# A change to a kernel

A Trainium2 kernel in raw Bass. Each change is traced through the code before it is run; then its result is given, and at the end why.

## The inputs

From the reference program:

~~~python
D_MODEL = 1024
BATCH = 1
SEQ = 256
DEPTH = 2
DEC_BATCH = 8
DEC_SEQ = 1
PAST_LEN = 2048
PAGE_SIZE = 128
GLA_HEADS = 4
GLA_DK = D_MODEL // 2 // GLA_HEADS
GLA_DV = D_MODEL // GLA_HEADS
GLA_RANK = 16
GLA_NORMALIZER = 16.0
GLA_CHUNK = 64
ATT_HEADS = 16
ATT_KV_HEADS = 4
ATT_DH = D_MODEL // ATT_HEADS
IDX_HEADS = 8
IDX_DH = 64
TOPK_MAX = 256
ATT_QBLK = 32
N_BUCKETS = 32
MAX_DISTANCE = 128
N_EXPERTS = 64
TOP_K = 8
N_GROUPS = 8
TOPK_GROUPS = 4
EXPERT_FF = 256
SHARED_FF = 256
ROUTE_SCALE = 2.5
MOE_BLK = 128
EPS = 1e-6
N_GLA_LAYERS = (DEPTH + 1) // 2
N_DSA_LAYERS = DEPTH // 2
kernel_name = 'gla_dsa_moe_hybrid_step'
~~~

The reference program's inputs, by name, type and shape:

~~~text
x_prompt: float32 [1, 256, 1024]
x_sample: float32 [8, 1, 1024]
c_prompt: float32 [1, 1024]
c_sample: float32 [8, 1024]
state_gla: float32 [1, 8, 4, 128, 256]
cache_k: float32 [1, 160, 128, 4, 64]
cache_v: float32 [1, 160, 128, 4, 64]
cache_idx_k: float32 [1, 160, 128, 64]
page_table: int32 [8, 16]
rel_bias: float32 [32, 16]
w_ada: float32 [2, 1024, 6144]
b_ada: float32 [2, 6144]
norm_mix: float32 [2, 1024]
norm_ffn: float32 [2, 1024]
norm_final: float32 [1024]
gla_w_in: float32 [1, 1024, 3088]
gla_w_g2: float32 [1, 16, 512]
gla_b_g2: float32 [1, 512]
gla_gnorm: float32 [1, 256]
gla_w_out: float32 [1, 1024, 1024]
dsa_w_in: float32 [1, 1024, 2120]
dsa_idx_ln_g: float32 [1, 64]
dsa_idx_ln_b: float32 [1, 64]
dsa_w_out: float32 [1, 1024, 1024]
moe_w_router: float32 [2, 1024, 64]
moe_router_bias: float32 [2, 64]
moe_w_gate: float32 [2, 64, 1024, 256]
moe_w_up: float32 [2, 64, 1024, 256]
moe_w_down: float32 [2, 64, 256, 1024]
shared_w_gate: float32 [2, 1024, 256]
shared_w_up: float32 [2, 1024, 256]
shared_w_down: float32 [2, 256, 1024]
~~~

## The kernel

This version passes the check below. Parts that the changes do not touch are left out, as marked.

~~~python
from contextlib import ExitStack
import math
import numpy as np
import concourse.bass as bass
from concourse import mybir
from concourse.bass import IndirectOffsetOnAxis, ds
F32 = mybir.dt.float32
BF16 = mybir.dt.bfloat16
I32 = mybir.dt.int32
U32 = mybir.dt.uint32
ALU = mybir.AluOpType
ACT = mybir.ActivationFunctionType
AX = mybir.AxisListType.X
P = 128
# ... lines 15 to 33 left out
NEG = -1e30
GONE = -2e38
# ... lines 36 to 38 left out
for _name, _w in (("ident", 128), ("tri", 128), ("gmask", 128), ("slot", 64), ("fold", 9), ("gtri", 64),
                  ("valid", 3), ("pcol", 1), ("jcol", 1), ("iota", NOV), ("scanm", 256),
                  ("m16", 128), ("rev", 128), ("expand", 128), ("cau", 128), ("row", 1), ("kvsel", 4), ("ones", 1), ("ones1024", 128),
# ... lines 42 to 55 left out
def constants():
# ... lines 57 to 76 left out
    c["cau"][:] = np.where(f <= p, 0.0, NEG)
# ... lines 78 to 118 left out
def build(nc, ins, outs):
    ctx = ExitStack()
    with ctx:
# ... lines 122 to 124 left out
        def S(name):
            if name not in sems:
                sems[name] = ctx.enter_context(nc.semaphore(name))
            return sems[name]
# ... lines 129 to 143 left out
        PS = ctx.enter_context(nc.psum_tensor("PS", [P, 8, 512], F32))
        cst = sb("cst", [P, NCONST])
        K = {k: cst[:, o:o + w] for k, (o, w) in CONST.items()}
# ... lines 147 to 183 left out
        dv = Chain(dve, "dve_chain")
        ac = Chain(act, "act_chain")
        def bank(i, n=512):
# ... lines 187 to 250 left out
        after = [(it_sh[0][0] + i) % WS for i in range(1, WS)]
# ... lines 252 to 344 left out
        def pe_ada_rows(l, i, b=0):
# ... lines 346 to 351 left out
            elif n >= 1:
# ... lines 353 to 360 left out
        def pe_ada_fold(l, i, b=0, odd=0):
            n = 8 * l + i
            pe.wait_ge(S("mod_rows"), n + 1)
            if n >= 1:
                pe.wait_ge(S("mod_T"), n)
# ... lines 366 to 382 left out
        def pe_next_fold(i):
            pe.wait_ge(S("mod_rows"), 9 + i)
            if i:
                pe.wait_ge(S("mod_T"), 8 + i)
            for j in range(6):
                m = pe.matmul(PS[:, 3, P + 96 * i + 16 * j:P + 96 * i + 16 * j + 9], mrow[:, j * P:(j + 1) * P], K["fold"],
                              start=True, stop=True)
            m.then_inc(S("mod_fold"), 1)
        def act_next_rows(i):
            s, _ = it_ada[1][i]
            act.wait_ge(S(f"slot_used{s}"), prior[it_ada[1][i]] + 1)
            if i:
                act.wait_ge(S("mod_fold"), 8 + i)
            else:
                route_dve(act, 0, "biased")
            ac(act.copy(mrow[:, 0:512], bank(0)))
            act.copy(mrow[:, 512:768], PS[:, 2, 0:256]).then_inc(S("mod_rows"), 1)
        def dve_next(i):
            dve.wait_ge(S("mod_fold"), 9 + i)
            dve.tensor_tensor(modT2[:, 1, 6 * i:6 * i + 6, :], PS[:, 3, P + 96 * i:P + 96 * i + 96].rearrange("p (k c) -> p k c", c=16)[:, :, 0:9],
                              bc(bT[:, 48 + 6 * i:54 + 6 * i], 2, 9), ALU.add).then_inc(S("mod_T"), 1)
        def pe_ada(l, items):
            for i in items:
                pe_ada_rows(l, i)
                pe_ada_fold(l, i)
        def act_ada(l, items=range(8), b=0):
            if l and 0 in items:
                act.wait_ge(S("route_dve"), RD["mask"] + 1)
            for i in items:
                item = it_ada[l][i]
                n = 8 * l + i
                act.wait_ge(S(f"slot_used{item[0]}"), prior[item] + 1)
                if n >= 1:
                    act.wait_ge(S("mod_fold"), n)
                b = 3 * (i % 2) if l else b
                ac(act.copy(mrow[:, 0:512], bank(b)))
                act.copy(mrow[:, 512:768], PS[:, b + 1, 0:256]).then_inc(S("mod_rows"), 1)
        def dve_ada(l, items=range(8), b=0):
            for i in items:
                dve.wait_ge(S("mod_fold"), 8 * l + i + 1)
                dve.tensor_tensor(modT2[:, l, 6 * i:6 * i + 6, :],
# ... lines 424 to 430 stand in the diff
            return ring[:, it_ada[1][7][0], 0, 0:768].rearrange("p (a n) -> p a n", a=3)
        def pe_late_rows(i, b, b2=None):
            s, _ = it_ada[1][i]
            item_ready(pe, it_ada[1][i])
            for t in range(3):
                for kk in range(2):
                    for g in range(4):
                        m = pe.matmul(PS[32 * g:32 * g + 32, (b2 or b + 1) if t == 2 else b, 256 * (t % 2):256 * (t % 2) + 256],
                                      cT[:, 2 * g + kk, :], wide(s)[:, 2 * g + kk, 256 * t:256 * t + 256],
                                      start=(kk == 0), stop=(kk == 1), skip_group_check=True)
            m.then_inc(S("late_rows"), 1)
            pe.wait_ge(S("late_rows"), i - 3)
            if i < 7:
                pe.sem_inc(S(f"slot_used{s}"), 1)
        def act_late_rows(i, b, b2=None):
            act.wait_ge(S("late_rows"), i - 3)
            act.wait_ge(S("mod_fold"), 8 + i)
            ac(act.copy(late_rows(i)[:, 0:2, :].rearrange("p a n -> p a n"), bank(b).rearrange("p (a n) -> p a n", a=2)))
            act.copy(late_rows(i)[:, 2, :], PS[:, b2 or b + 1, 0:256]).then_inc(S("mod_rows"), 1)
        def pe_late_fold(i, b, c0):
            s, _ = it_ada[1][i]
            pe.wait_ge(S("mod_rows"), 9 + i)
            for j in range(6):
                m = pe.matmul(PS[:, b, c0 + 16 * j:c0 + 16 * j + 9], late_rows(i)[:, j // 2, P * (j % 2):P * (j % 2) + P], K["fold"],
                              start=True, stop=True)
            m.then_inc(S("mod_fold"), 1)
            if i == 7:
                pe.wait_ge(S("mod_fold"), 16)
                pe.sem_inc(S(f"slot_used{s}"), 1)
        def dve_late(i, b, c0):
            dve.wait_ge(S("mod_fold"), 9 + i)
            dve.tensor_tensor(modT2[:, 1, 6 * i:6 * i + 6, :], PS[:, b, c0:c0 + 96].rearrange("p (k c) -> p k c", c=16)[:, :, 0:9],
                              bc(bT[:, 48 + 6 * i:54 + 6 * i], 2, 9), ALU.add).then_inc(S("mod_T"), 1)
        norm_sq = arena[:, 0:KT * TOK].rearrange("p (k t) -> p k t", k=KT)
        XSQ = [0, 1, 9, 25, 33]
        COLS = [slice(0, P), slice(P, TOK)]
        def act_norm(n, sqbuf, b, between=None):
# ... lines 468 to 471 left out
            elif n:
# ... lines 473 to 597 left out
        def pe_gla():
# ... lines 599 to 607 left out
            pe.wait_ge(S("mod_T"), 5)
            for m_ in range(24):
# ... lines 610 to 614 left out
                elif m_ == 16:
                    pe.wait_ge(S("proj_dve"), 16)
                elif m_ >= 18:
# ... lines 618 to 637 left out
                if m_ == 15:
                    pe_ada_fold(0, 7, 4)
                    pe.wait_ge(S("mod_T"), 8)
# ... lines 641 to 645 left out
        def pe_gla_core(step):
# ... lines 647 to 651 left out
            elif step == 1:
# ... lines 653 to 657 left out
            elif step == 2:
# ... lines 659 to 663 left out
            elif step == 3:
# ... lines 665 to 671 left out
            elif step == 4:
                pe.wait_ge(S("gla_dve"), GD["kmask"] + 1)
                pe_updates(0)
            elif step == 5:
                pe_within(0)
            elif step == 6:
                pe_across(1)
            elif step == 7:
# ... lines 680 to 769 left out
        def dve_out_proj(n):
            if n == 0:
                dve.memset(hT[:, :, TOK:TP], 0.0)
            dve.wait_ge(S("mod_T"), 15 if n else 8)
# ... lines 774 to 1045 left out
        def pe_route(l):
            if l:
                pe_late_rows(7, 5)
# ... lines 1049 to 1062 left out
            if l:
                pe_late_fold(7, 7, 256)
# ... lines 1065 to 1124 left out
            if l == 0:
                pe_next_fold(3)
                pe.wait_ge(S("mod_T"), 12)
# ... lines 1128 to 1165 left out
        def pe_bank6(l, n):
            if n == 4:
                pe.wait_ge(S("over_sb"), l + 1)
            elif n in (2, 6, 8):
# ... lines 1170 to 1198 left out
        def pe_add_pair(l, m, par, parts):
# ... lines 1200 to 1202 left out
            elif 1 in parts:
# ... lines 1204 to 1209 left out
        def pe_body(l, i, n, h2, u, s, wsem, wval, over):
# ... lines 1211 to 1232 left out
            elif not over:
# ... lines 1234 to 1238 left out
            elif b == 0:
# ... lines 1240 to 1252 left out
            elif over:
                pe_turn_half(l, h2 + 1, 1, i + NE // 4, 1)
            elif not over and b == 0:
# ... lines 1256 to 1311 left out
        def dve_route(l):
# ... lines 1313 to 1322 left out
            if l:
                dve_late(7, 7, 256)
# ... lines 1325 to 1339 left out
            dv(dve.tensor_scalar(rank, rank, TOPG - 0.5, NEG, ALU.is_ge, ALU.mult))
# ... lines 1341 to 1344 left out
            for T in range(TT):
                ins_ = dve.match_replace(rep[:, T, :], top8[:, T, :], msk[:, T, :], GONE)
            dv(ins_)
            dv(dve.tensor_scalar(Mf, rep, GONE, None, ALU.is_equal))
# ... lines 1349 to 1430 left out
        def dve_experts(l):
            def body(i, n, h2, u, over):
# ... lines 1433 to 1451 left out
                if isinstance(n, int):
# ... lines 1453 to 1456 left out
                    elif n == 3:
# ... lines 1458 to 1607 left out
        sc, sw = X2[:, 0:384], X2[:, 384:768]
# ... lines 1609 to 1647 left out
        def sp_dsa():
# ... lines 1649 to 1658 left out
            sp.wait_ge(S("x_new"), 3)
            sp.wait_ge(S("mod_T"), 12)
            sp.dma_start(mrow[:, 0:NDSAC], ins["dsac"]).then_inc(S("dsa_in"), 16)
            sp.dma_start(digs, ins["dsai"]).then_inc(S("dsa_in"), 16)
            for g in range(4):
                sp.dma_start(relb4[32 * g:32 * g + 32, :], ins["rel_bias"]).then_inc(S("dsa_in"), 16)
            sp_ada(1, [4])
            sp.wait_ge(S("bias_out"), 16)
            pe_at(sp, "chunk")
            for h in range(0, AH, 4):
                src = bass.AP(bias_d.tensor, bias_d[h:h + 4].offset, [[1, P], [384, 4], [1, 256]])
                sp.dma_start(Mb_[:, h:h + 4, :], src).then_inc(S("Mb"), 16)
        def wide_a(s):
            return slot_flat(s)[:, 0:KT * 584].rearrange("p (k n) -> p k n", k=KT)
        def sp_dout(i):
            load_512(it_dout[i], ins["dsa_w_out"][0], 512 * i)
        def pool_keys():
            rows = ins["cache_idx_k"][0].rearrange("a (r t) d -> (a r) (t d)", t=16)
            pool.wait_ge(S("setup_taken"), 2)
            for b in range(DEC):
                if b == 6:
                    pool.wait_ge(S("x_new"), 3)
                pool.indirect_dma_start(out=raw[b // 2][:, b % 2, :], out_offset=None, in_=rows,
                                        in_offset=IndirectOffsetOnAxis(ap=prow[:, b:b + 1], axis=0)).then_inc(S("keys_in"), 16)
        def pool_rows():
            rows = [ins[n][0].rearrange("a t h d -> (a t) (h d)") for n in ("cache_k", "cache_v")]
            dve_at(pool, "idx")
            for dst, src, name, hold in ((Kg, rows[0], "kg_in", hold_k), (Vg, rows[1], "vg_in", hold_v)):
                pool.wait_ge(S(f"slot_used{hold[0]}"), hold[1])
                for h in range(2):
                    for b in range(DEC):
                        pool.indirect_dma_start(out=dst[:, h, b, :], out_offset=None, in_=src,
                                                in_offset=IndirectOffsetOnAxis(ap=phys[:, h, b:b + 1], axis=0)).then_inc(S(name), 16)
                    pool.wait_ge(S(name), 16 * DEC * (h + 1))
        TILES = [("ki", 0, 0)] + [("qi", 0, i) for i in range(4)]
# ... lines 1694 to 1700 stand in the diff
            s = item[0]
            if j in (0, 5, 11):
                item_ready(pe, item)
            if j == 1:
                pe.wait_ge(S("dproj_dve"), 1)
            elif j == 8:
                dve_at(pe, "S")
            elif j >= 9:
                pe.wait_ge(S("dproj_act"), j - 4)
            w = wide_a(s) if it == 0 else wide(s)
            for k in range(KT):
                if j == 0:
                    pe_chunk(2, k)
                if kind in ("q", "ki"):
                    for r in range(2):
                        c0 = 512 if kind == "ki" else 256 * r + 64 * g
                        m = pe.matmul(PS[64 * r:64 * r + 64, tile_bank(j), 0:TOK], w[:, k, c0:c0 + 64],
                                      hT[:, k, 0:TOK], start=(k == 0), stop=(k == KT - 1), skip_group_check=True)
                    continue
                c0 = P * g if kind == "qi" else 512 + P * g
                m = pe.matmul(PS[:, tile_bank(j), 0:TOK], w[:, k, c0:c0 + P], hT[:, k, 0:TOK], start=(k == 0), stop=(k == KT - 1))
            m.then_inc(S("dproj"), 1)
            if j in (10, 16):
                pe.wait_ge(S("dproj"), j + 1)
                pe.sem_inc(S(f"slot_used{s}"), 1)
        def pe_dsa():
            pe_warm(7)
            for j in range(5):
                pe_tile(j)
                if j == 1:
                    pe.matmul(PS[:, 5, 0:TOK], K["blk64"], kiT, start=True, stop=True).then_inc(S("dsa_pe"), 1)
                elif j == 2:
                    dve_at(pe, "ki_sq")
                    pe.matmul(PS[:, 5, 0:TOK], K["blk64"], dsq, start=True, stop=True).then_inc(S("dsa_pe"), 1)
            s = it_dsa[0][0]
# ... lines 1736 to 1740 left out
            pe.wait_ge(S("dproj_act"), 4)
# ... lines 1742 to 1762 left out
            def turn_keys(c):
                for u in range(4):
                    for t in range(4):
                        for o in range(2):
                            m = pe.matmul(PS[64 * o:64 * o + 64, 4 + u, t * P:(t + 1) * P], raw[u][:, o, 256 * c + 64 * t:256 * c + 64 * t + 64], K["ident"], start=(t == 0), stop=True, skip_group_check=True)
                m.then_inc(S("keys_T"), 1)
            def score_keys(c):
                pe.wait_ge(S("relu"), 5 + c)
                for u in range(4):
                    m = pe.matmul(PS[32 * u:32 * u + 32, c, :], Qidx[:, u, :], KTc[c % 2][:, u, :], start=True, stop=True, skip_group_check=True)
                m.then_inc(S("kscore"), 1)
            turn_keys(0)
            for h in range(4, IH):
                own_scores(h)
            for c in range(4):
                pe.wait_ge(S("keys_act"), 2 * c + 2)
                pe.wait_ge(S("keys_dve"), 2 * c + 2)
                if c < 3:
                    turn_keys(c + 1)
                score_keys(c)
            for u in range(4):
                m = pe.matmul(PS[32 * u:32 * u + 32, 4, 0:1], Qidx[:, u, :], kin2[:, u:u + 1], start=True, stop=True, skip_group_check=True)
            m.then_inc(S("dsa_pe"), 1)
            pe.wait_ge(S("keys_T"), 4)
            pe.sem_inc(S(f"slot_used{hold_raw[0]}"), 1)
            pe.wait_ge(S("krelu"), 5)
            for c in range(16):
                for o in range(2):
                    pe.matmul(PS[64 * o:64 * o + 64, 5, 0:P], Bm[:, 15 - c + 64 * o:79 - c + 64 * o], Rl[:, P * c:P * c + P],
                              start=(c == 0), stop=(c == 15), skip_group_check=True)
            for o in range(2):
                m = pe.matmul(PS[64 * o:64 * o + 64, 5, P:P + 1], Bm[:, 64 * o:64 * o + 64], rself, start=True, stop=True, skip_group_check=True)
            m.then_inc(S("dsa_pe"), 1)
            for j in range(5, 15):
                pe_tile(j)
                if j == 10:
# ... lines 1799 to 1809 stand in the diff
                    q = slice(32 * (b // 2), 32 * (b // 2) + 32)
                    m = pe.matmul(PS[:, b, 130 * h:130 * h + 130], OH2[q, b % 2, P * h:P * h + P], cumv[q, :], start=True, stop=True)
            m.then_inc(S("dsa_pe"), 1)
            def logits(it):
                T, kv = it // 4, it % 4
                if it >= 2:
                    pe.wait_ge(S("logit_sb"), it if T else it - 1)
                r = slice(64 * (kv % 2), 64 * (kv % 2) + 64)
                for g in range(4):
                    dst = PS[:, g // 2, 256 * (g % 2):256 * (g % 2) + 2 * P] if T else PS[:, it % 2, P * g:P * g + P]
                    pe.matmul(dst, qT[r, (kv // 2) * 4 + g, T * P:(T + 1) * P], kT[r, kv // 2, 0:P * (T + 1)],
                              start=(g % (2 if T else 4) == 0), stop=False, skip_group_check=True)
                if it == 0:
                    pe.wait_ge(S("Mb"), 64)
                if T:
                    for b in range(2):
                        m = pe.matmul(bank(b), K["rev"], Mb_[:, 4 * kv + 2 * b:4 * kv + 2 * b + 2, :], start=False, stop=True, skip_group_check=True)
                else:
                    m = pe.matmul(bank(it % 2), K["rev"], Mb_[:, 4 * kv:4 * kv + 4, P:2 * P], start=False, stop=True, skip_group_check=True)
                m.then_inc(S("asc"), 1)
            def turn_probs(it):
                T, b2 = it // 4, it % 2
                pe.wait_ge(S("probs"), it + 1)
                if it >= 2:
                    pe.wait_ge(S("p_T_sb"), it - 1)
                for st in range(T + 1):
                    for g in range(4):
                        m = pe.transpose(PS[:, 4 + 2 * b2 + st, g * P:(g + 1) * P], A2[it % 3][:, g, st * P:(st + 1) * P], K["ident"])
                m.then_inc(S("p_T"), 1)
            def mix_values(it):
                T, kv = it // 4, it % 4
                pe.wait_ge(S("p_T_sb"), it + 1)
                if it == 4:
                    pe.wait_ge(S("att_o_sb"), 1)
                for g in range(4):
                    ft = kv * 2 + g // 2
                    for st in range(T + 1):
                        m = pe.matmul(PS[64 * (g % 2):64 * (g % 2) + 64, 2 + ft // 4, (ft % 4) * P:(ft % 4 + 1) * P],
                                      vtk[:, st, kv * 64:(kv + 1) * 64], PTs[it % 2][:, st, g, :], start=(st == 0), stop=(st == T))
                m.then_inc(S("pv"), 1)
# ... lines 1850 to 1858 stand in the diff
                    pe.transpose(PS[:, 5, 256 * T + P * i:256 * T + P * i + P], vTt[:, i, T * P:(T + 1) * P], K["ident"])
                pe.transpose(PS[:, 6, 64 * T:64 * T + 64], kiT[0:64, T * P:(T + 1) * P], K["ident"][0:64, 0:64])
            for i in range(2):
                pe.transpose(PS[0:DEC, 7, P * i:P * i + P], kT[:, i, SEQ:TOK], K["ident"])
                pe.transpose(PS[0:DEC, 7, 256 + P * i:256 + P * i + P], vTt[:, i, SEQ:TOK], K["ident"])
            pe.transpose(PS[0:DEC, 6, 128:192], kiT[0:64, SEQ:TOK], K["ident"][0:64, 0:64]).then_inc(S("dsa_pe"), 1)
            for it in range(2, 11):
                if it < 8:
                    logits(it)
                if it == 8:
                    pe.wait_ge(S("logit_sb"), 8)
# ... lines 1870 to 1883 stand in the diff
            dve_at(pe, "oht")
            for h in range(2):
                for g in range(2):
                    m = pe.transpose(PS[:, 1, (2 * h + g) * P:(2 * h + g + 1) * P], OHt[:, h, 4 * g:4 * g + 4, :].rearrange("p b n -> p (b n)"), K["ident"])
            m.then_inc(S("dsa_pe"), 1)
            pe.wait_ge(S("kg_in"), 16 * 16)
            def turn_rows(b):
                if b >= 4:
                    pe.wait_ge(S("krow_sb"), b - 3)
                for Pq in range(2):
                    for h in range(2):
                        m = pe.transpose(PS[:, 4 + b % 4, (2 * Pq + h) * P:(2 * Pq + h + 1) * P], Kg[:, h, b, P * Pq:P * Pq + P], K["ident"])
                m.then_inc(S("krow_T"), 1)
            turn_rows(0)
            pe.wait_ge(S("mod_T"), 15)
            turn_rows(1)
            dve_at(pe, "Qs")
            pe.wait_ge(S("ohb_sb"), 1)
            for b in range(DEC):
                if b + 2 < DEC:
                    turn_rows(b + 2)
                pe.wait_ge(S("krow_sb"), b + 1)
                for Pq in range(2):
                    m = pe.matmul(PS[:, 0, 0:257], Qs[:, Pq, b * P:(b + 1) * P], KTs[b % 4][:, Pq, :], start=(b == 0 and Pq == 0), stop=False, skip_group_check=True)
                m.then_inc(S("klogit"), 1)
            for g in range(2):
                for h in range(2):
                    pe.matmul(PS[:, 0, P * h:P * h + P], RB[:, g, :], OHb[:, h, g, :], start=False, stop=False, skip_group_check=True)
                pe.matmul(PS[:, 0, 256:257], RB[:, g, :], DC["dist0"], start=False, stop=False, skip_group_check=True)
            pe.matmul(PS[:, 0, 255:257], K["m16"], selm, start=False, stop=True, skip_group_check=True).then_inc(S("dsa_pe"), 1)
            pe.wait_ge(S("klogit"), DEC)
            pe.sem_inc(S(f"slot_used{hold_k[0]}"), 1)
            pe.wait_ge(S("att_o_sb"), 2)
            dve_at(pe, "sprob")
            for h in range(2):
# ... lines 1919 to 1940 left out
        def dve_dsa():
# ... lines 1942 to 1968 left out
            dv(dve.tensor_tensor(Bm[:, 15:143:16], PS[:, 4, 16:24], DC["m0"], ALU.mult))
            dve.sem_inc(S("dsa_dve"), 1)
            def weigh(h):
                dve.wait_ge(S("relu"), h + 1)
                for T in range(2):
                    c = slice(P * T, P * T + P * (T + 1))
                    if h:
                        ins_ = dve.scalar_tensor_tensor(out=sc[:, c], in0=rl[h % 2][:, c], scalar=wtk[:, T, h:h + 1], in1=sc[:, c], op0=ALU.mult, op1=ALU.add)
                    else:
                        ins_ = dve.tensor_scalar(sc[:, c], rl[0][:, c], wtk[:, T, 0:1], None, ALU.mult)
                ins_.then_inc(S("isum"), 1)
                dve.wait_ge(S("isum"), h + 1)
            def keys_half(c):
                dve.wait_ge(S("keys_T"), c + 1)
                if c >= 2:
                    dve.wait_ge(S("kscore"), c - 1)
                for u in (2, 3):
                    dve.tensor_copy(KTc[c % 2][:, u, :], bank(4 + u)).then_inc(S("keys_dve"), 1)
            def own_round(rnd):
                src = sc if rnd == 0 else sw
                dve.max(m8[:, 0, :], src[:, 0:P])
                dv(dve.max(m8[:, 1, :], src[:, P:384]))
                dve.match_replace(sw[:, 0:P], m8[:, 0, :], src[:, 0:P], GONE)
                dv(dve.match_replace(sw[:, P:384], m8[:, 1, :], src[:, P:384], GONE))
            for h in range(4):
                weigh(h)
            keys_half(0)
            for h in (4, 5):
                weigh(h)
            keys_half(1)
            for h in (6, 7):
                weigh(h)
            dve.tensor_tensor(sc[:, 0:P], sc[:, 0:P], K["cau"], ALU.add)
            dv(dve.tensor_tensor(sc[:, 256:384], sc[:, 256:384], K["cau"], ALU.add))
            keys_half(2)
# ... lines 2004 to 2014 stand in the diff
            dve.sem_inc(S("dsa_dve"), 1)
            def at_least(n):
                for j in range(n):
                    ins_ = dve.tensor_scalar(junk[j], Sc, candf[:, j:j + 1], None, ALU.is_ge, ALU.add, accum_out=cnt7[:, j:j + 1])
                dv(ins_)
                dv(dve.transpose(turn1, cnt7))
                dv(dve.tensor_reduce(tot2, turn1.rearrange("p (s c) -> p s c", s=2), AX, ALU.add))
                dv(dve.tensor_copy(spread.rearrange("p (s c) -> p s c", s=2), bc(tot2, 2, 16)))
                dv(dve.transpose(turn2, spread))
                dv(dve.tensor_scalar(turn1, turn2, 255.5, None, ALU.is_ge, ALU.add, accum_out=digit))
            dv(dve.memset(candf[:, 0:1], 0.0))
            at_least(1)
            dv(dve.tensor_scalar(ubits, digit, -1.0, None, ALU.add))
            for i, shift in enumerate(DIGITS):
                n = 7 if shift or i < 10 else 1
                if n == 1:
                    dve.memset(cnt7[:, 1:7], 0.0)
                dv(dve.tensor_tensor(cand[:, 0:n], ubits.broadcast_to([P, n]), digs[:, 7 * i:7 * i + n], ALU.bitwise_xor))
                at_least(n)
                dv(dve.tensor_scalar(step_i, digit, float(1 << shift), None, ALU.mult))
                dv(dve.tensor_tensor(ubits, ubits, step_i, ALU.bitwise_xor))
            dve.tensor_scalar(gt_, Sc, ubitsf, None, ALU.is_gt, ALU.add, accum_out=gteq[:, 0:1])
            dve.tensor_scalar(eq_, Sc, ubitsf, None, ALU.is_equal, ALU.add, accum_out=gteq[:, 1:2]).then_inc(S("dsa_dve"), 1)
# ... lines 2038 to 2043 stand in the diff
            dve.tensor_tensor(low[:, 1:2], low[:, 0:1], pre[:, 1:2], ALU.subtract)
            dv(dve.tensor_tensor(low[:, 2:3], low[:, 0:1], pre[:, 1:2], ALU.min))
            dv(dve.scalar_tensor_tensor(out=eq_, in0=scan_, scalar=low[:, 1:2], in1=eq_, op0=ALU.is_le, op1=ALU.mult))
            dve.tensor_tensor(low[:, 2:3], low[:, 2:3], pre[:, 0:1], ALU.add)
            dv(dve.tensor_tensor(gt_, gt_, eq_, ALU.add))
            dv(dve.tensor_tensor_scan(scan_, K["ones"].broadcast_to([P, 129]), gt_, 0.0, ALU.mult, ALU.add))
            dve.tensor_scalar(cumv[:, 0:P], scan_[:, 0:P], low[:, 2:3], None, ALU.add)
            dve.tensor_tensor(low[:, 3:4], low[:, 2:3], scan_[:, P:P + 1], ALU.add)
            dve.tensor_scalar(cumv[:, P:P + 1], pgb, float(PAGE), None, ALU.mult)
            dve.tensor_copy(cumv[:, P + 1:P + 2], DC["left"])
            dve.tensor_scalar(selm[:, 0:1], gt_[:, P:P + 1], NEG, None, ALU.mult)
            dv(dve.tensor_scalar(first2, DC["par"], low[:, 2:3], None, ALU.add))
            dv(dve.scalar_tensor_tensor(out=selm[:, 1:2], in0=DC["is15"], scalar=NEG, in1=selm[:, 0:1], op0=ALU.mult, op1=ALU.subtract))
# ... lines 2057 to 2063 stand in the diff
            dv(dve.tensor_copy(left, picked[:, :, :, P + 1]))
            for b in range(DEC):
                for h in range(2):
                    ins_ = dve.tensor_scalar(X3[:, 2048 + P * (8 * h + b):2048 + P * (8 * h + b) + P], PS[:, b, 130 * h:130 * h + P], DC["kslot"][:, h:h + 1], None, ALU.is_le, ALU.add, accum_out=pos[:, h, b:b + 1])
                if b == 3:
                    ins_.then_inc(S("dsa_dve"), 1)
            dv(ins_)
            dv(dve.scalar_tensor_tensor(out=phys, in0=pos, scalar=float(PAGE - 1), in1=base_, op0=ALU.min, op1=ALU.add))
            dv(dve.tensor_tensor(left, left, pos, ALU.subtract))
            dve.sem_inc(S("dsa_dve"), 1)
            def masked(it):
                T = it // 4
                n = P * (T + 1)
                if it >= 3:
                    dve.wait_ge(S("p_T"), it - 2)
                dve.wait_ge(S("asc"), it + 1)
                src = PS[:, 0:2, :].rearrange("p b (g n) -> p (b g) n", g=2) if T else bank(it % 2).rearrange("p (g n) -> p g n", g=4)
                dve.scalar_tensor_tensor(out=A2[it % 3][:, :, 0:n], in0=src, scalar=DH ** -0.5, in1=bc(sw[:, P * T:P * T + n], 1, 4),
                                         op0=ALU.mult, op1=ALU.add).then_inc(S("logit_sb"), 1)
            def largest(it):
                dve.wait_ge(S("logit_sb"), it + 1)
                dv(dve.tensor_reduce(mx, A2[it % 3][:, :, 0:P * (it // 4 + 1)], AX, ALU.max))
                dve.tensor_scalar(nm[it % 2], mx, -1.0, None, ALU.mult).then_inc(S("nmax"), 1)
            def normed(it):
                n = P * (it // 4 + 1)
                a = A2[it % 3][:, :, 0:n]
                dve.wait_ge(S("pexp"), it + 1)
                dv(dve.reciprocal(rs[it % 2], rs[it % 2]))
                dve.tensor_tensor(a, a, bc(rs[it % 2], 2, n), ALU.mult).then_inc(S("probs"), 1)
            for it in range(8):
                masked(it)
# ... lines 2095 to 2102 stand in the diff
            dve.tensor_tensor(OHt.rearrange("p h b n -> p (h b) n"), GE[:, :, 0:32], GE[:, :, 1:33], ALU.subtract).then_inc(S("dsa_dve"), 1)
            dve.tensor_tensor(RB.rearrange("p g (b h) -> p (g b) h", h=AH), bc(relb4, 1, 16), bc(DC["rbmask"], 2, AH), ALU.mult)
            dv(dve.memset(Qs, 0.0))
            for Pq in range(2):
                for r in range(2):
                    q = slice(64 * r, 64 * r + 64)
                    dst = Qs[q, Pq, :].rearrange("p (b x) -> p b x", x=144)[:, :, (2 * Pq + r) * 4:(2 * Pq + r) * 4 + 4]
                    ins_ = dve.tensor_copy(dst, qT[q, 4 * Pq:4 * Pq + 4, SEQ:TOK].rearrange("p g b -> p b g"))
            ins_.then_inc(S("dsa_dve"), 1)
            dve_late(6, 5, 0)
            pe_at(dve, "slogit")
            dv(dve.tensor_reduce(mxn[:, 0:1], PS[:, 0, 0:257], AX, ALU.max))
            dve.tensor_scalar(mxn[:, 3:4], mxn[:, 0:1], -(DH ** -0.5), None, ALU.mult).then_inc(S("dsa_dve"), 1)
            dve.wait_ge(S("sexp"), 1)
            dv(dve.reciprocal(mxn[:, 0:1], mxn[:, 1:2]))
            dv(dve.tensor_scalar(Sx[:, 0:257], Sx[:, 0:257], mxn[:, 0:1], None, ALU.mult))
            dve.tensor_scalar(selfP, K["expt"], Sx[:, 256:257], None, ALU.mult).then_inc(S("dsa_dve"), 1)
            pe_at(dve, "pn")
            dve.tensor_copy(Pn[0:DEC, :], PS[0:DEC, 3, 0:P]).then_inc(S("dsa_dve"), 1)
            pe_at(dve, "so_done")
            for kv in range(KVH):
                dst = Osel.rearrange("p (b c d) -> p b c d", b=2, c=2)[:, :, 0]
                src = PS[:, 1, :].rearrange("p (b k d) -> p k b d", b=2, k=KVH)[:, kv]
                if kv == 0:
                    dv(dve.tensor_scalar(dst, src, K["kvsel"][:, 0:1], None, ALU.mult))
                else:
                    dv(dve.scalar_tensor_tensor(out=dst, in0=src, scalar=K["kvsel"][:, kv:kv + 1], in1=dst, op0=ALU.mult, op1=ALU.add))
            copies = Osel.rearrange("p (b c d) -> p b c d", b=2, c=2)
            dve.tensor_copy(copies[:, :, 1], copies[:, :, 0]).then_inc(S("dsa_dve"), 1)
            pe_at(dve, "osel_T")
            for r in range(2):
                q = slice(64 * r, 64 * r + 64)
                ins_ = dve.tensor_copy(oT[q, :, SEQ:TOK], PS[q, 0, 0:256].rearrange("p (b h) -> p h b", h=32)[:, r:AH:2, :])
            ins_.then_inc(S("mix_in"), 1)
        def act_dsa():
            def evict(j):
                dst = [kiT] + [qiT[:, i] for i in range(4)] + [qT[:, i] for i in range(4)] + [kT[:, 0], kT[:, 1]] + [qT[:, i] for i in range(4, 8)] + [vTt[:, 0], vTt[:, 1]]
                act.wait_ge(S("dproj"), j + 1)
                act.copy(dst[j], PS[:, tile_bank(j), 0:TOK]).then_inc(S("dproj_act"), 1)
            for j in range(1, 5):
                evict(j)
                if j == 2:
                    pe_at(act, "ki_var")
                    act.activation(lrs, PS[:, 5, 0:TOK], ACT.Sqrt, bias=K["eps"]).then_inc(S("ki_rms"), 1)
            def key_relu(c):
                act.activation(Rl.rearrange("p (g r t) -> p t g r", r=8, t=16)[:, 4 * c:4 * c + 4], bank(c).rearrange("p (t g r) -> p t g r", t=4, r=8),
                               ACT.Relu, scale=IDH ** -0.5).then_inc(S("krelu"), 1)
            def relu(h):
                act.wait_ge(S("isc"), h + 1)
                if h >= 2:
                    act.wait_ge(S("isum"), h - 1)
                act.activation(rl[h % 2], PS[:, h % 4, 0:384], ACT.Relu, scale=IDH ** -0.5).then_inc(S("relu"), 1)
            for h in range(4):
                relu(h)
            for c in range(4):
                if c in (1, 2):
                    relu(2 * c + 2)
                    relu(2 * c + 3)
                act.wait_ge(S("keys_T"), c + 1)
                if c >= 2:
                    act.wait_ge(S("kscore"), c - 1)
                for u in (0, 1):
                    act.copy(KTc[c % 2][:, u, :], bank(4 + u)).then_inc(S("keys_act"), 1)
                if c >= 1:
                    act.wait_ge(S("kscore"), c)
                    key_relu(c - 1)
            act.wait_ge(S("kscore"), 4)
            key_relu(3)
            pe_at(act, "self")
            act.activation(rself, PS[:, 4, 0:1], ACT.Relu, scale=IDH ** -0.5).then_inc(S("krelu"), 1)
            def exps(it):
                n = P * (it // 4 + 1)
                act.wait_ge(S("nmax"), it + 1)
                for g in range(4):
# ... lines 2177 to 2188 stand in the diff
            act.copy(vtk, PS[:, 5, :].rearrange("p (t n) -> p t n", t=2))
            act.copy(kitk, PS[:, 6, 0:P].rearrange("p (t n) -> p t n", t=2))
            act.copy(k8[0:DEC, :], PS[0:DEC, 7, 0:256])
            act.copy(v8[0:DEC, :], PS[0:DEC, 7, 256:512])
            act.copy(ki8[0:DEC, :], PS[0:DEC, 6, 128:192]).then_inc(S("kv_tok"), 1)
            tokv = lambda t: t[0, 0].rearrange("(t p) h d -> p t (h d)", p=P)
            kv_out = ((tokv(outs["k_p"]), ktk), (tokv(outs["v_p"]), vtk), (outs["ki_p"][0, 0].rearrange("(t p) d -> p t d", p=P), kitk),
                             (outs["k_s"][0, :, 0].rearrange("b h d -> b (h d)"), k8[0:DEC, :]), (outs["v_s"][0, :, 0].rearrange("b h d -> b (h d)"), v8[0:DEC, :]),
                      (outs["ki_s"][0, :, 0], ki8[0:DEC, :]))
            def probs_out(it):
                T = it // 4
                act.wait_ge(S("p_T"), it + 1)
                if it >= 2:
                    act.wait_ge(S("pv"), it - 1)
                act.copy(PTs[it % 2][:, 0:T + 1].rearrange("p s g t -> p s (g t)"), PS[:, 4 + 2 * (it % 2):5 + 2 * (it % 2) + T, :]).then_inc(S("p_T_sb"), 1)
            def mixed_out(T):
                act.wait_ge(S("pv"), 4 * T + 4)
                act.copy(oT[:, :, T * P:(T + 1) * P], PS[:, 2:4, :].rearrange("p b (f t) -> p (b f) t", t=P)).then_inc(S("att_o_sb"), 1)
            act.wait_ge(S("kv_tok"), 1)
            for it in range(2, 10):
                if it == 7:
                    mixed_out(0)
                if it < 8:
                    exps(it)
# ... lines 2213 to 2220 stand in the diff
            mixed_out(1)
            pe_at(act, "ohb")
            act.copy(OHb.rearrange("p h g n -> p (h g n)"), bank(1)).then_inc(S("ohb_sb"), 1)
            for b in range(DEC):
                act.wait_ge(S("krow_T"), b + 1)
                if b >= 4:
                    act.wait_ge(S("klogit"), b - 3)
                act.copy(KTs[b % 4][:, :, 0:256], bank(4 + b % 4).rearrange("p (q n) -> p q n", q=2))
                act.copy(KTs[b % 4][:, :, 256], kT[:, :, SEQ + b]).then_inc(S("krow_sb"), 1)
            dve_at(act, "snmax")
            act.activation(Sx[:, 0:257], PS[:, 0, 0:257], ACT.Exp, bias=mxn[:, 3:4], scale=DH ** -0.5, accum_out=mxn[:, 1:2]).then_inc(S("sexp"), 1)
            pe_at(act, "p_turn")
            act.copy(PT.rearrange("p h c -> p (h c)"), PS[:, 2, 0:256]).then_inc(S("pt_sb"), 1)
            act.wait_ge(S("kv_out"), 96)
        fin = arena[:, 2112:2112 + KT * TOK].rearrange("p (k t) -> p k t", k=KT)
        orow = [arena[:, 4400 + D * i:4400 + D * (i + 1)] for i in range(3)]
        def dve_final():
            dve_rms(4)
            for k in range(KT):
                ins_ = dve.scalar_tensor_tensor(out=fin[:, k, :], in0=xT[:, k, :], scalar=vT[:, 32 + k:33 + k], in1=rstd[:], op0=ALU.mult, op1=ALU.mult)
            ins_.then_inc(S("dsa_dve"), 1)
            for T in range(TT):
                n = P if T < 2 else DEC
                dve.wait_ge(S("dsa_pe"), PE_STEP[f"rows{T}"])
                dve.tensor_copy(orow[T][0:n, :], PS[0:n, 2 + 2 * T:4 + 2 * T, :].rearrange("p b n -> p (b n)")).then_inc(S("dsa_dve"), 1)
        def pe_final():
            pe_warm(9)
            pe.wait_ge(S("dsa_dve"), DVE_STEP["final"])
            for T in range(TT):
                n = P if T < 2 else DEC
                for k in range(KT):
                    m = pe.transpose(PS[0:n, 2 + 2 * T + k // 4, (k % 4) * P:(k % 4 + 1) * P], fin[:, k, T * P:T * P + n], K["ident"])
                m.then_inc(S("dsa_pe"), 1)
        def sp_final():
            for T in range(TT):
# ... lines 2256 to 2300 left out
        def _(dve_):
# ... lines 2302 to 2307 left out
            dve.wait_ge(S("mod_T"), 3)
# ... lines 2309 to 2324 left out
        def _(act_):
# ... lines 2326 to 2339 left out
            act_late_rows(7, 5)
# ... lines 2341 to 2384 left out
~~~

## The check

Each version is built for the chip and then run in the instruction-level simulator with its race detector on. The run must end, and the outputs must be finite and agree with the reference within bounds. A version can fail by a data race, a semaphore race, a deadlock, NaN or inf, wrong values, a read of memory that it has not written, or a refusal by the build. The simulator fills memory that was never written with NaN and refuses most reads of bytes that still belong to an earlier tile. The race detector takes semaphore waits and drains, with what follows from them, as order. Queue order serves between TensorE's matmuls and transposes, except in the row-tile case below; on another engine it does not order a compute instruction's write after an earlier compute instruction's read, whatever the distance. It also counts as data races, when nothing orders them, two engines on one PSUM bank and 32-partition quadrant, reads included; two matmuls from different row tiles of one tiling mode into one bank and quadrant; and two Pool instructions in which different Q7 cores both read or both write the same 16 partitions, the cores being counted from each operand's start partition. A wait on an engine's compute instruction covers its earlier compute instructions. Most reads of SBUF or PSUM bytes last written under another tensor's name are refused, padding included.

## Change 1, to the kernel above

~~~diff
--- before.py
+++ after.py
@@ -424,7 +424,7 @@
                                   PS[:, b + 2, 128 * l * (i % 2):128 * l * (i % 2) + 96].rearrange("p (k c) -> p k c", c=16)[:, :, 0:9],
                                   bc(bT[:, 48 * l + 6 * i:48 * l + 6 * i + 6], 2, 9), ALU.add).then_inc(S("mod_T"), 1)
         def late_rows(i):
-            if i == 4:
+            if i < 6:
                 return kvt[:, 0:3]
             if i < 7:
                 return hT[:, 4:7, 0:2 * P]
@@ -1694,7 +1694,7 @@
         for _i in range(2):
             TILES += [("q", 1 + _i, g) for g in range(4)] + [("kv", 1 + _i, g) for g in range(2)]
         def tile_bank(j):
-            return j % 4 if j < 5 else 4 + (j + 1) % 4 if j < 16 else 3
+            return j % 4 if j < 5 else 4 + (j + 1) % 4
         def pe_tile(j):
             kind, it, g = TILES[j]
             item = it_dsa[it]
@@ -1799,11 +1799,14 @@
                     pe_late_rows(4, 0)
                 elif j == 12:
                     pe_late_fold(4, 1, 256)
+            pe_late_rows(5, 2)
             dve_at(pe, "gteq")
             pe.matmul(PS[:, 0, 0:2], lowtri, gteq, start=True, stop=True)
             pe.matmul(PS[:, 0, 2:3], K["m16"], gteq[:, 0:1], start=True, stop=True).then_inc(S("dsa_pe"), 1)
             pe_tile(15)
-            pe.wait_ge(S("dproj_act"), 15)
+            pe_late_fold(5, 3, 256)
+            pe_tile(16)
+            pe.wait_ge(S("dproj_act"), 16)
             dve_at(pe, "oh")
             for b in range(DEC):
                 for h in range(2):
@@ -1850,9 +1853,7 @@
             dve_at(pe, "four_picked")
             logits(0)
             logits(1)
-            pe_tile(16)
             dve_at(pe, "idx")
-            pe.wait_ge(S("dproj_act"), 16)
             for T in range(2):
                 for i in range(2):
                     pe.transpose(PS[:, 4, 256 * T + P * i:256 * T + P * i + P], kT[:, i, T * P:(T + 1) * P], K["ident"])
@@ -1870,14 +1871,8 @@
                     pe_late_rows(6, 0)
                 if it == 2:
                     pe.wait_ge(S("kv_tok"), 1)
-                elif it == 7:
-                    pe.wait_ge(S("mod_T"), 14)
                 if it < 10:
                     turn_probs(it - 2)
-                if it == 2:
-                    pe_late_rows(5, 5, 7)
-                elif it == 4:
-                    pe_late_fold(5, 7, 256)
                 if it > 2:
                     mix_values(it - 3)
             pe_late_fold(6, 5, 0)
@@ -2004,11 +1999,8 @@
             own_round(0)
             own_round(1)
             keys_half(3)
-            for rnd in range(2, 8):
+            for rnd in range(2, 5):
                 own_round(rnd)
-            dv(dve.tensor_scalar(sw, sw, GONE, NEG, ALU.not_equal, ALU.mult))
-            dve.tensor_tensor(sw[:, 0:P], sw[:, 0:P], K["cau"], ALU.add)
-            dv(dve.tensor_tensor(sw[:, 256:384], sw[:, 256:384], K["cau"], ALU.add))
             pe_at(dve, "chunk")
             dve.tensor_copy(Sc[:, 0:P], PS[:, 5, 0:P])
             dv(dve.tensor_tensor(Sc[:, P:P + 1], PS[:, 5, P:P + 1], DC["selfneg"], ALU.add))
@@ -2038,6 +2030,7 @@
             dve_at(dve, "gteq")
             dv(dve.tensor_tensor_scan(scan_, K["ones"].broadcast_to([P, 129]), eq_, 0.0, ALU.mult, ALU.add))
             dve_late(4, 1, 256)
+            own_round(5)
             pe_at(dve, "prefix")
             dv(dve.tensor_copy(pre, PS[:, 0, 0:3]))
             dv(dve.tensor_scalar(low[:, 0:1], pre[:, 2:3], -1.0, 256.0, ALU.mult, ALU.add))
@@ -2057,7 +2050,13 @@
             for s in range(2):
                 dv(dve.tensor_scalar(ohtmp, DC["iota"], first2[:, s:s + 1], None, ALU.is_ge))
                 dv(dve.scalar_tensor_tensor(out=OH2[:, s, :], in0=DC["iota"], scalar=low[:, 3:4], in1=ohtmp, op0=ALU.is_lt, op1=ALU.mult))
+            dve_late(5, 3, 256)
             dve.sem_inc(S("dsa_dve"), 1)
+            for rnd in (6, 7):
+                own_round(rnd)
+            dv(dve.tensor_scalar(sw, sw, GONE, NEG, ALU.not_equal, ALU.mult))
+            dve.tensor_tensor(sw[:, 0:P], sw[:, 0:P], K["cau"], ALU.add)
+            dv(dve.tensor_tensor(sw[:, 256:384], sw[:, 256:384], K["cau"], ALU.add))
             pe_at(dve, "picked")
             picked = PS[:, :, 0:260].rearrange("p b (h x) -> p h b x", h=2)
             dve.tensor_copy(base_, picked[:, :, :, P])
@@ -2095,8 +2094,6 @@
                 largest(it)
                 if it >= 1:
                     normed(it - 1)
-                if it == 5:
-                    dve_late(5, 7, 256)
             normed(7)
             flat16 = lambda a: a.rearrange("p h b -> p (h b)")
             dv(dve.tensor_tensor(GE, bc(flat16(left), 2, 33), bc(DC["lb"], 1, 16), ALU.is_ge))
@@ -2177,12 +2174,13 @@
                     a = A2[it % 3][:, g, 0:n]
                     ins_ = act.activation(a, a, ACT.Exp, bias=nm[it % 2][:, g:g + 1], accum_out=rs[it % 2][:, g:g + 1])
                 ins_.then_inc(S("pexp"), 1)
-            for j in range(5, 16):
+            for j in range(5, 17):
                 evict(j)
                 if j == 10:
                     act_late_rows(4, 0)
+                elif j == 14:
+                    act_late_rows(5, 2)
             exps(0)
-            evict(16)
             exps(1)
             pe_at(act, "kv_T")
             act.copy(ktk, PS[:, 4, :].rearrange("p (t n) -> p t n", t=2))
@@ -2213,8 +2211,6 @@
                 elif it == 8:
                     act_late_rows(6, 0)
                 probs_out(it - 2)
-                if it == 2:
-                    act_late_rows(5, 5, 7)
                 if it in (3, 4, 5):
                     for dst, src in kv_out[2 * it - 6:2 * it - 4]:
                         act.dma_start(dst, src).then_inc(S("kv_out"), 16)
~~~

### Trace

1. Hunks in order.
- `late_rows`: item 5 moves from `hT[:, 4:7, 0:2 * P]` to `kvt[:, 0:3]`.
- `tile_bank`: tile 16 moves from bank 3 to bank 5.
- `pe_dsa`: `pe_late_rows(5, 2)` (banks 2 and 3) now precedes the `gteq` matmuls. `pe_late_fold(5, 3, 256)` (bank 3) and `pe_tile(16)` follow tile 15, and the `dproj_act` wait becomes 16.
- Further down in PE: the old tile 16, its wait, the `mod_T` 14 wait, and the old rows and fold 5 (banks 5 and 7) go.
- `dve_dsa`: rounds 5, 6, 7 and the mask building on `sw` move later. `dve_late(5, 3, 256)` goes before the `dsa_dve` increment that follows `OH2`. The old `dve_late(5, 7, 256)` goes.
- `act_dsa`: `evict(16)` joins the loop, `act_late_rows(5, 2)` follows `evict(14)`, and the old call goes.

2. `kvt` reuse. Does ACT overwrite rows that fold 4 still reads? `act_late_rows(5)` has `act.wait_ge(S("mod_fold"), 8 + i)`, which is 13. Fold 4 is the increment that makes 13, on its last matmul, so `kvt` has been read. The shape also fits: three rows of 256, as for item 4. Where `kvt` lies and what else reads it is left out.

3. Banks 2 and 3 before `pe_late_rows(5, 2)`. The last printed users are `score_keys(c)`, banks 0 to 3, read by `key_relu(c)`. PE holds `pe.wait_ge(S("krelu"), 5)` before the chunk matmuls, and the fifth increment is `rself`, after `key_relu(3)`. The ACT reads have finished. Rows 5 fills bank 2 columns 0:512 and bank 3 columns 0:256.

4. Bank 3 between rows and fold. Fold 5 writes columns 256:352 after `pe.wait_ge(S("mod_rows"), 14)`. ACT increments `mod_rows` on the bank 3 copy, and its bank 2 copy went through `ac`. Between rows and fold, PE writes bank 0 (`gteq`) and bank 4 (tile 15: 4 + 16 % 4), neither of which ACT reads for item 5. This pair is ordered.

5. Tile banks. Tile 16 gives 4 + 17 % 4 = 5, last used by tile 12 (4 + 13 % 4 = 5). `pe.wait_ge(S("dproj_act"), j - 4)` is 12, and `evict(12)` makes 12, because evictions start at j = 1. Tile 15 is in bank 4 with tile 11 and waits for 11. The wait of 16 before `oh` covers `evict(16)`, so bank 5 is free for the picking matmuls.

6. Waits in a circle? ACT after `evict(14)` needs `late_rows` 2 and `mod_fold` 13. PE issues rows 5 after tile 14 and fold 4 at j = 12. PE's fold 5 needs `mod_rows` 14 from ACT, which needs nothing from tile 15. DVE's `dve_late(5)` needs `mod_fold` 14, which PE reaches after only `gteq`, an earlier DVE event. Then PE waits for `oh`. No circle in the printed lines. `item_ready` for item 5 before tile 16 frees its slot depends on the ring order, which is left out.

7. `hT`. Item 6 still writes `hT[:, 4:7]`. `mod_fold` 14 now comes before tile 16, which reads `hT`. However, ACT passes `evict(16)`, waiting for `dproj` 17, long before `act_late_rows(6, 0)`. That closes the overwrite.

8. `sw` and the rounds. Rounds 0 to 4, then 5, then 6 and 7, keep their order. Each ends in `dv`, as does the last `K["cau"]` addition before `masked(0)`. `src` and `m8` are not written by the printed lines in between. Aliases of X2 are left out.

9. The `oh` signal. After the change DVE runs:
`dv(dve.scalar_tensor_tensor(out=OH2[:, s, :], ...))`
`dve_late(5, 3, 256)`
`dve.sem_inc(S("dsa_dve"), 1)`
The body of `dve_late` is a wait on `mod_fold` 14 and a `tensor_tensor` that reads `PS[:, 3, 256:352]` and carries only `.then_inc(S("mod_T"), 1)`. There is no `dv` and no wait on `mod_T` before the `sem_inc`. Does the increment signal that this read is over?

10. The Trainium skill's PSUM page states that the sequencer waits only for earlier instructions to be dispatched, so an increment on a separate sequencer instruction, with no wait or drain for the earlier work, is not a completion signal. The kernel's other uses agree: `pe.wait_ge(S("late_rows"), i - 3)` stands before `pe.sem_inc`, likewise `keys_T`, `klogit` and `dproj`, and each printed `dve.sem_inc` follows a `dv`. Before the change this one followed `dv(... OH2 ...)`. A wait on a later engine instruction would cover the read, but the standalone increment is not such a completion.

11. What PE does next: `dve_at(pe, "oh")`, then for b in 0 to 7 and h in 0 to 1 a matmul into `PS[:, b, 130 * h:130 * h + 130]`. At b = 3, h = 0 it writes bank 3 columns 0:130. At h = 1 it writes 130:260, overlapping 256:260 of the modulation fold. All four quadrants are shared with the DVE read, so the bank conflicts even without the byte overlap.

12. Can another wait order it? Between fold 5 and these matmuls PE waits on `dproj_act` 12 and 16 and on `oh`. None follows from the `mod_T` increment of `dve_late(5)`: ACT's evictions wait on `dproj` alone. The later `mod_T` 15 wait is far below, and the wait on 14 was removed. The pair stays open; `cumv` and `OH2` themselves are covered by the earlier `dv`.

13. Compare `dve_late(4, 1, 256)`, which also lacks a `dv` of its own. It is followed by chained engine work, `own_round(5)` and the low/prefix steps, whose completions DVE waits for before `oh`. So bank 1 is safe, whereas item 5 has nothing between itself and the increment.

14. Weighing: the only firm fault is the unordered DVE read of bank 3 against the PE write of bank 3, four columns of bytes included. In time the read may well finish first, since PE writes banks 0 to 2 before; but the detector judges order, not timing. The hidden ring order and `kvt` aliasing are open but unsupported. The forecast is a data race on PSUM bank 3. What could save the version is the detector treating the standalone increment as completing after earlier DVE work.

Verdict before the run: it fails with a data race (chance of passing: 22 in 100).

### Result

The version failed with a data race.

~~~text
PsumBankConflict: PSUM bank conflict (core 0): PE WRITE(PS) and the earlier DVE READ(PS) both use PSUM bank 3, partitions 0-31, and nothing orders them: the earlier instruction is DVE instruction #1064 and engine PE is only synchronized with DVE instructions through #1063.
Prior Instruction I-6247 : DVE TensorTensor wait:S[mod_fold]>=14 out=[dt.float32@modT_set+702:[[864, 128], [1, 54]]] in=[dt.float32@PS_set+1792:[[4096, 128], [16, 6], [1, 9]], dt.float32@bT_set+78:[[96, 128], [1, 6], [0, 9]]] op=AluOpType.add  update:S[mod_T]++1
Current Instruction I-3209 :  PE Matmult out=[dt.float32@PS_set+1536:[[4096, 128], [1, 130]]] in=[dt.float32@arena_set+553849:[[17088, 32], [1, 130]], dt.float32@arena_set+561019:[[17088, 32], [1, 128]]] start_tensor_calc=True stop_tensor_calc=True tile_size=(32, 128) tile_position=(32, 0) 
~~~

## Trying a fix

Step 9 found this: the DVE read #1064, I-6247 on `mod_fold` 14, meets PE's write I-3209 in bank 3, while `oh` covers DVE only through #1063. The repair must make DVE wait for `mod_T` 14 before its `sem_inc`; the mask building needs no move.

~~~diff
--- before.py
+++ after.py
@@ -2052,4 +2052,5 @@
                 dv(dve.scalar_tensor_tensor(out=OH2[:, s, :], in0=DC["iota"], scalar=low[:, 3:4], in1=ohtmp, op0=ALU.is_lt, op1=ALU.mult))
             dve_late(5, 3, 256)
+            dve.wait_ge(S("mod_T"), 14)
             dve.sem_inc(S("dsa_dve"), 1)
             for rnd in (6, 7):
~~~

Item 5 makes `mod_T` 9 + 5 = 14, so the new wait ends only when the bank 3 read is complete, and the following increment carries that to PE. Item 6 makes 15 later on the same engine, so the count is not ambiguous. No circle arises, because the fold needs nothing after `oh`. What remains is a likely hidden alias of `kvt`, or of the buffers of the moved rounds, after this point. Chance of passing: 84 in 100.

The patched version passed the check.

The run confirms that DVE's wait for `mod_T` 14 closes the fault and that no second one was hidden, though the patched version was not run on a chip. The patch cures the fault and keeps the whole change. It gives up only that DVE may dispatch its increment and round 6 before that read completes. The wait need not stand in DVE, as the proposal's "must" has it: PE could wait for `mod_T` 14 itself, before the picking matmuls. The likely aliases in the forecast were a guess at left-out lines.

## Why change 1 failed

The rule on bank and quadrant comes from the check and from the Trainium skill's PSUM page, which also gives the rule on the bare increment that step 10 uses. Before the change, `dve.sem_inc` followed the `dv` on `OH2` directly. Fold 5 was then read from bank 7, and PE's wait for `mod_T` 14 at `it == 7` came after that read.

On a chip nothing would hold the matmul back either: a collision raises `PSUM_COLLISION` and spoils the read. Whether timing would meet it is not run.

The trace in hindsight. The forecast before the run of the change was right. Steps 9 to 12 decided it. Step 11's byte overlap at h = 1 (130 to 259 against 256 onward) is arithmetically right but belongs to a later matmul than the one named; that one shares only the bank and partitions with the read.

Step 12's list of PE's waits leaves out the wait on its own `dproj` 17 at the end of `pe_tile(16)`; that wait orders nothing of DVE's, so the conclusion stands. Step 13 holds: item 4's read is followed by chained DVE work. The doubts on ring order (step 6), `kvt` (step 2) and aliases of X2 (step 8) rested on left-out lines; the patched version, which differs by one wait, settles them for the check.

To carry over. When an engine instruction is moved between a chained instruction and a bare `sem_inc`, check whether the consumer of that increment conflicts with what the moved instruction reads or writes, be it the same bytes or the same PSUM bank and quadrant. If so, and nothing else orders the two, wait for the completion of the moved instruction or of a later one on its engine, either before the `sem_inc` or in the consumer, or put an explicit drain of that engine before the `sem_inc`.
